# A change to a kernel

A Trainium2 kernel in raw Bass. Each change is traced through the code before it is run; then its result is given, and at the end why.

## The inputs

From the reference program:

~~~python
D_MODEL = 1024
BATCH = 1
SEQ = 256
DEPTH = 2
N_EVEN = (DEPTH + 1) // 2
N_ODD = DEPTH // 2
EPS = 1e-6
CONF_WIDTH = D_MODEL // 2
CONF_KERNEL = 31
LRU_WIDTH = D_MODEL // 2
LRU_HEADS = 8
LRU_HEAD_DIM = LRU_WIDTH // LRU_HEADS
LRU_CONV = 4
LRU_C = 8.0
AB_IN = 2 * CONF_WIDTH + 2 * LRU_WIDTH
AB_OUT = CONF_WIDTH + LRU_WIDTH
ML_HEADS = 8
ML_V_DIM = D_MODEL
ML_HEAD_V = ML_V_DIM // ML_HEADS
ML_HEAD_QK = ML_HEAD_V // 2
ML_QK_DIM = ML_HEADS * ML_HEAD_QK
ML_CHUNK = 64
ML_IN = 2 * ML_QK_DIM + 2 * ML_V_DIM + 2 * ML_HEADS
D_FF = int(math.ceil(8 * D_MODEL / 3 / 256)) * 256
GRID_W = 64
CTX_LEN = 256
N_Q_HEADS = 8
N_KV_HEADS = 2
GQA_GROUP = N_Q_HEADS // N_KV_HEADS
HEAD_DIM = 64
WINDOW = 128
ATT_BLOCK = 128
ROPE_BASE = 10000.0
Q_DIM = N_Q_HEADS * HEAD_DIM
KV_DIM = N_KV_HEADS * HEAD_DIM
SG_GROUPS = 8
SG_HEAD = 64
SG_WIDTH = SG_GROUPS * SG_HEAD
SG_CHUNK = 128
EVEN_IN = Q_DIM + 2 * KV_DIM + 2 * SG_WIDTH
EVEN_MIX = Q_DIM + SG_WIDTH
CONV_WIDTH = D_MODEL
def setup_inputs(seed=0):
    out = dict(first_inputs(seed))
    for name, value in second_inputs(seed + 1).items():
        if name != "x":
            out[name + "_2"] = value
    return out
def setup_inputs(seed=0):
    import zlib
    import numpy as np
    out = dict(_drawn_inputs(seed))
    spreads = {}
    factors = {'lru_b_a': 8.0,
     'lru_b_x': 8.0,
     'ctx_2': 6.314,
     'c_ctx_2': 2.826,
     'b_ada_2': 2.928,
     'g_norm2_2': 3.016,
     'attn_sink_2': 8.0,
     'g_sgu_2': 6.092,
     'b_spatial_2': 6.629,
     'b_router_group_2': 8.0,
     'b_router_expert_2': 8.0}
    for name, (base, spread) in spreads.items():
        noise = np.random.default_rng([zlib.crc32(name.encode()), seed]).standard_normal(out[name].shape)
        drawn = base * np.exp(spread * noise) if base else spread * noise
        out[name] = __import__('jax').numpy.asarray(drawn.astype(out[name].dtype))
    for name, factor in factors.items():
        out[name] = (out[name] * factor).astype(out[name].dtype)
    return out
~~~

## The kernel

This version passes the check below. Parts that the changes do not touch are left out, as marked.

~~~python
from contextlib import ExitStack
import concourse.bass as bass
from concourse import mybir
F32 = mybir.dt.float32
ALU = mybir.AluOpType
ACT = mybir.ActivationFunctionType
AX = mybir.AxisListType.X
P = 128
D = 1024
KT = D // P
T = 256
TT = T // P
DFF = 2816
FT = DFF // P
CH = 512
RING = 6
SLOT = KT * CH
# ... lines 18 to 20 left out
HTL = HALF // P
# ... lines 22 to 25 left out
GROUPS = 4
# ... lines 27 to 33 left out
PLACES = RING // 2 + 1
# ... lines 35 to 40 left out
MADE = 6
CAP = 64
# ... lines 43 to 49 left out
FAST = range(1, 5)
QUARTERS = 7
QW = HTL * CH // 2
DOWN_SLICES = (4, 4, 3)
# ... lines 54 to 60 stand in the diff
ADA_ROWS = (tuple((0, c) for c in range(4, 12)) + ((1, 0), (1, 1), (1, 2)), tuple((1, c) for c in range(3, 12)))
ADA_LOADS = ((), (0, 1), (2,), (3, 4), (5,), (6,))
ADA_IN_DOWN = (((7, 8), (9, 10), ()), ((7, 8), (), ()))
VEC_SIZES = [("pre_mix_g", 16), ("post_mix_g", 16), ("pre_ffn_g", 16), ("post_ffn_g", 16), ("ab_b_in", 16),
# ... lines 65 to 100 left out
class Turns:
    def __init__(self, engine):
        self.engine, self.given, self.taken = engine, {}, {}
    def give(self, instruction, sem):
        instruction.then_inc(sem, 1)
        self.given[sem] = self.given.get(sem, 0) + 1
    def take(self, sem, n=1):
        self.taken[sem] = self.taken.get(sem, 0) + n
        self.engine.wait_ge(sem, self.taken[sem])
    def skip(self, sem, n):
        self.taken[sem] = self.taken.get(sem, 0) + n
    def own(self, sem, but=0):
        if self.given[sem] > but:
            self.engine.wait_ge(sem, self.given[sem] - but)
def half(t):
    return slice(t * P, (t + 1) * P)
def build(nc, a, out):
    with ExitStack() as ctx:
        def sb(name, shape):
            return ctx.enter_context(nc.sbuf_tensor(name, shape, F32))
        def sem(name):
            return ctx.enter_context(nc.semaphore(name))
        ring = sb("ring", [P, RING, SLOT])
# ... lines 124 to 153 left out
        marks = ctx.enter_context(nc.sbuf_tensor("marks", [P, CH], mybir.dt.bfloat16))
# ... lines 155 to 157 left out
        ps = ctx.enter_context(nc.psum_tensor("ps", [P, 8, 512], F32))
# ... lines 159 to 170 left out
        def region(at, *shape, n=P):
            size = 1
            for s in shape:
                size *= s
            assert at + size <= WORK
            w = work[0:n, at:at + size]
            if len(shape) == 2:
                return w.rearrange("p (a b) -> p a b", a=shape[0])
            return w
# ... lines 180 to 200 left out
        conf_taps = ring[:, TAPS_SLOT, :].rearrange("p (n c) -> p n c", c=QUAD)
# ... lines 202 to 209 left out
        sum_tokens = sq[:].rearrange("p k t -> p (k t)").rearrange("p (j k t) -> p j k t", j=4, k=HTL)
        fifth = tmp[:].rearrange("p a t -> p (a t)")
# ... lines 212 to 218 left out
        q_m = region(0, HTL, T)
        k_m = region(1024, HTL, T)
        v_m = region(2048, TT, D)
# ... lines 222 to 227 stand in the diff
        darg = region(11312, 2, 384)
        pm = region(11312, 2, 384)
        head_rows = bd.rearrange("p a b c -> p (a b c)").rearrange("p (a b) -> p a b", a=4)
# ... lines 231 to 317 left out
        slot_loaded = [sem(f"slot{s}_loaded") for s in range(RING)]
        tiles_act = sem("tiles_for_act")
        tiles_dve = sem("tiles_for_dve")
# ... lines 321 to 334 left out
        S = {n: sem(n) for n in names}
# ... lines 336 to 354 left out
        gate_chunks, up_chunks, down_chunks, ada_chunks = ([[], []] for i in range(4))
        def ffn_chunks(l):
            def ada_chunk(i):
                ada_chunks[l].append(len(chunks))
                of, c = ADA_ROWS[l][i]
# ... lines 360 to 406 left out
        def loads_of(place, half, last, last_w=2):
# ... lines 408 to 411 left out
        def arrivals(n):
            for first in moe_first:
                if 0 <= n - first < 3 * NEXP:
                    place, half = (n - first) % RING // 2, (n - first) % 2
                    return int((n - first) // RING < loads_of(place, half, NEXP // 2 - 1))
            return n != unused
        def landed(n):
            return 16 * sum(arrivals(m) for m in range(n % RING, n + 1, RING))
# ... lines 420 to 425 left out
        SPARE_DMAS = [sum(spare_dmas(i, half) for i, _ in matrices(RING // 2, TURNING - 1)) for half in range(2)]
# ... lines 427 to 429 left out
        for l in range(2):
            for n in pair_chunks[2 * l:2 * l + 2]:
                made_by += 2
                released[n] = (S["ada_made"], made_by)
            for n in ada_chunks[l]:
# ... lines 435 to 453 stand in the diff
        h_count = []
        squares_read = []
        gate_bank = []
# ... lines 457 to 459 left out
        def _(pe):
            turn = Turns(pe)
            freed = {}
            owner = [None] * 8
            state = {"chunk": 0, "bank": 0, "stat": 0}
            mm = nc.tensor.matmul
            def open_bank(b):
                if owner[b] is not None:
                    pe.wait_ge(*owner[b])
            def close_bank(b, last, full, free, reads=1):
                turn.give(last, full)
                bank_of[full].append(b)
                freed[free] = freed.get(free, 0) + reads
                owner[b] = (free, freed[free])
            def next_bank():
                state["bank"] = (state["bank"] + 1) % 4
                open_bank(state["bank"])
                return state["bank"]
            def stat_bank():
                state["stat"] ^= 1
                open_bank(4 + state["stat"])
                return 4 + state["stat"]
            def next_chunk(n=None):
                if n is None:
                    while state["chunk"] in pair_chunks:
                        state["chunk"] += 1
                    n = state["chunk"]
                    state["chunk"] += 1
                pe.wait_ge(slot_loaded[n % RING], landed(n))
                _, nk, cols = chunks[n]
                return n, ring[:, n % RING, 0:nk * cols].rearrange("p (k c) -> p k c", k=nk)
            def release(n, full):
                released[n] = (full, turn.given[full])
# ... lines 493 to 523 left out
            def ada_group(i, rows, first=False, last=False):
# ... lines 525 to 527 left out
                for g, row in enumerate(rows):
                    done = mm(ps[QUAD * g:QUAD * g + QUAD, 7, :], one_hot(i, QUAD), row, start=first, stop=last,
                              skip_group_check=True)
# ... lines 531 to 534 left out
            def made_group(l, j):
                n = len(ADA_ROWS[l])
                rows = [made[:, q % MADE, :] for q in range(GROUPS * j, min(GROUPS * (j + 1), n))]
# ... lines 538 to 572 left out
            def first_chunk(n, w):
                banks = [next_bank() for m in range(4)]
                for k in range(KT):
                    if k == KT - 2:
                        sum_stats()
                    if n == 0 and k in START:
                        pe.wait_ge(piece_loaded[START.index(k)], START_DMAS[START.index(k)])
                        if k == START[-1]:
                            pe.wait_ge(slot_loaded[0], 16)
# ... lines 582 to 633 left out
            def halves_project():
# ... lines 635 to 637 left out
                def part(m, half_, b, at, s):
                    w, src = (w_0, w_1)[m // 4], (gin, y_conf)[half_]
                    for k in range(HTL):
                        if half_ and m == 0:
                            turn.take(S["mixed"])
                        last = mm(ps[:, b, at:at + s.stop - s.start],
                                  w[:, HTL * (1 - half_) + k, (m % 4) * P:(m % 4 + 1) * P], src[:, k, s],
                                  start=(half_ == 0 and at == 0 and k == 0), stop=(half_ == 1 and k == HTL - 1),
                                  skip_group_check=True)
# ... lines 647 to 679 left out
            def quarter_products(l, c):
# ... lines 681 to 686 left out
                def add(b, tile_of, rows, begins, first_sum=None):
                    for w in range(2):
                        if first_sum is not None:
                            pe.wait_ge(S["weights_summed"], 8 * u + first_sum + w)
# ... lines 691 to 702 left out
                low, high = h[:, 0:HTL], h[:, HTL:KT]
# ... lines 704 to 715 left out
                pe.wait_ge(S["tokens_summed"], tokens_by(l))
                add(6, summed(0), sum_tokens[:, 0], True, 1)
                pe.wait_ge(S["seeded"], seeds + 1)
                add(1, summed(1), sum_tokens[:, 1], False, 5)
                add(0, plain(HTL, 0), high[:, :, half(0)], False)
                pe.wait_ge(S["seeded"], seeds + 3)
                pe.wait_ge(S["weights_summed"], 8 * u + 4)
                add(2, plain(0, 2), sum_tokens[:, 2], False)
                add(1, summed(2), high[:, :, half(1)], False, 7)
                pe.wait_ge(S["seeded"], seeds + 4)
# ... lines 726 to 734 left out
            def down_slice(l, s):
# ... lines 736 to 738 left out
                low, high = ff[:, ks], ff[:, SECOND_K + ks.start:SECOND_K + ks.stop]
# ... lines 740 to 758 left out
                def sums_by(weights, token):
                    pe.wait_ge(S["weights_summed"], 8 * u + weights)
                    pe.wait_ge(S["tokens_summed"], tokens_by(l, s) + token)
                if s < len(DOWN_SLICES) - 1:
# ... lines 763 to 770 left out
                    pe.wait_ge(S["tokens_summed"], tokens_by(l, s) + 4)
# ... lines 772 to 775 left out
                    pe.wait_ge(S["weights_summed"], 8 * u + 8)
# ... lines 777 to 808 left out
            def ffn(l):
                ready = S["h_ready"]
                for c in (0, 5):
# ... lines 812 to 816 left out
                    for m in range(wg.shape[2] // P):
                        if c:
                            gate_bank.append(product(wg, m, h, tiles_act, S["ffn_gate_read"]))
                        product(wu, m, h, tiles_dve, S["hidden"], ready, b=None if c else (6, 0, 2, 3)[m])
                        ready = None
                    if c:
                        release(ng, tiles_dve)
                    release(nu, tiles_dve)
                    if c == 0:
                        if l:
                            ada_turned(PAIR_COPIES)
                        for fast in FAST:
                            if fast == FAST.stop - 1:
# ... lines 830 to 837 left out
                state["chunk"] = max(down_chunks[l][-1]) + 1
            ffn(0)
            seam_chunk(*next_chunk(), late=4)
            freed[S["mq"]] = HTL
            dense(h, tiles_act, S["mq"], S["h_ready"], spare=True)
            pe.wait_ge(consts_loaded, 16 * 8)
            b = stat_bank()
            for k in range(KT):
                at = QUAD * (k % GROUPS)
# ... lines 847 to 868 stand in the diff
                last = nc.tensor.transpose(ps[:, b, 8 * t:8 * t + 8], ghead[:, 0, t * P:(t + 1) * P],
                                           ident[0:8, 0:8])
            close_bank(b, last, tiles_dve, S["acol_ready"])
            turn.take(S["scans_or_norms_ready"])
            for i in range(HEADS // 2):
                b = (6, 7, 4, 5)[i]
                open_bank(b)
# ... lines 876 to 883 stand in the diff
                for i in range(2):
                    mm(ps[:, banks[i], 0:T], k_m[rows[i], n // 2, 0:P], q_m[rows[i], n // 2, :], start=True, stop=True)
                for i in range(2):
                    close_bank(banks[i], mm(ps[:, banks[i], T:T + P], k_m[rows[i], n // 2, P:T], q_m[rows[i], n // 2, P:T],
                                            start=True, stop=True), tiles_dve, S["weighted"])
            def head_squares(n):
                turn.take(S["squares"])
                return mm(ps[0:8, 5, 0:T], one_hot(n, HEADS), sq[:, n, :], start=(n == 0), stop=(n == HEADS - 1),
                          skip_group_check=True)
            def out_gate(m):
                product(gate_chunk[m // 4][1], m % 4, h, tiles_act, S["mo"])
                if m % 4 == 3:
                    release(gate_chunk[m // 4][0], tiles_act)
            turn.take(S["mq"], 8)
            pair_scores(0)
            turn.take(S["mv"], 4)
            gate_chunk = []
            for n in range(HEADS):
                turn.take(S["weighted"])
                b = 6 + n % 2
                open_bank(b)
                mm(ps[:, b, 0:T], v_m[:, 0, n * P:(n + 1) * P], pm[:, n % 2, 0:T], start=True, stop=False,
                   skip_group_check=True)
                close_bank(b, mm(ps[:, b, P:T], v_m[:, 1, n * P:(n + 1) * P], pm[:, n % 2, T:T + P],
                                 start=False, stop=True, skip_group_check=True), tiles_act, S["head_out"])
                if n == 0:
                    open_bank(4)
                mm(ps[0:8, 4, 0:T], one_hot(n, HEADS), pm[:, n % 2, 0:T], start=(n == 0), stop=False,
                   skip_group_check=True)
# ... lines 913 to 1082 left out
            def latent_project(src, l, halves=None, ready=None):
                rows = stat_bank()
# ... lines 1085 to 1110 left out
                for t in range(TT):
                    mm(ps[:, b, 128 + t:129 + t], ssum[:, half(t)], ones[:, 0:1], start=False, stop=False,
                       skip_group_check=True)
# ... lines 1114 to 1118 left out
                for t in range(TT):
                    last = mm(ps[:, b, 128 + t:129 + t], sq[:, KT - 1, half(t)], ones[:, 0:1], start=False, stop=True,
                              skip_group_check=True)
# ... lines 1122 to 1203 left out
            def add_rows(m, of_first=False, begins=False):
                rows = first_yt[m // 4][:, m % 4 * P:(m % 4 + 1) * P] if of_first else yt[:, m * P:(m + 1) * P]
# ... lines 1206 to 1209 left out
            def half_arrived(first, w, i, half, moved=False):
# ... lines 1211 to 1223 left out
                elif half == 0 or not whole:
                    done = loads_of(place, half, i, w) if known else loads_of(place, half, TURNING - 1) + i - TURNING + 1
                    pe.wait_ge(slot_loaded[n % RING], landed(n) + 16 * done)
# ... lines 1227 to 1243 left out
            def all_tokens(e_, first):
                for b in range(4, 8):
                    for s in (slice(0, T), slice(T, 2 * T)):
                        mm(ps[:, b, s], zeros[:, 0:P], zeros[:], start=(s.start == 0), stop=False,
                           skip_group_check=True)
# ... lines 1249 to 1291 left out
            def gathered_tokens(e_, first):
# ... lines 1293 to 1339 left out
                def down(i):
                    pe.wait_ge(e_["hg_ready"], i + 1)
                    for c in range(2):
# ... lines 1343 to 1347 left out
                        for k in range(HTL):
                            if in_two and k == HTL // 2:
                                half_arrived(first, 2, i, c)
                            for e in range(2):
                                at = k * PAIR + e * CAP
                                tile, to = tile_of(first, 2, i, c, e, k), ps[e * CAP:(e + 1) * CAP, c, :]
                                if kept_apart(2, i, c):
                                    to = to.rearrange("p (a b) -> p a b", a=4)
# ... lines 1356 to 1439 left out
        def _(sp):
            sp.dma_start(vec[:, 0:16], a["vec"][:, 0:16]).then_inc(first_gains, 16)
            for i, (k, end) in enumerate(zip(START, START[1:] + (KT,))):
# ... lines 1443 to 1446 left out
                sp.dma_start(ring[:, 0, k * CH:end * CH].rearrange("p (k c) -> p k c", c=CH),
                             chunks[0][0][:, k:end, :]).then_inc(piece_loaded[i] if end < KT else slot_loaded[0], 16)
            sp.wait_ge(piece_loaded[1], START_DMAS[1])
            sp.dma_start(vec[:, 16:NVEC], a["vec"][:, 16:NVEC]).then_inc(vec_loaded, 16)
            def load(n):
                if n >= RING:
                    sp.wait_ge(*released[n - RING])
                put(n)
            def put(n):
                src, nk, cols = chunks[n]
                sp.dma_start(ring[:, n % RING, 0:nk * cols].rearrange("p (k c) -> p k c", k=nk), src).then_inc(
                    slot_loaded[n % RING], 16)
            def load_experts(l):
                first, e_ = moe_first[l], E[l]
                weights = [a["w_gate"], a["w_up"], a["w_down"]]
                def load_whole(w, pair):
                    place, _ = place_of(w, pair)
                    src = weights[w][l, pair]
                    if place < RING // 2:
                        s = (first + 2 * place) % RING
                        sp.dma_start(ring[:, s:s + 2, :].rearrange("p e c -> p (e c)"), src).then_inc(slot_loaded[s], 16)
# ... lines 1468 to 1470 left out
                def load_half(w, pair, half):
                    place, _ = place_of(w, pair)
                    src = weights[w][l, pair][:, half * SLOT:(half + 1) * SLOT]
                    if place < RING // 2:
                        s = (first + 2 * place + half) % RING
                        sp.dma_start(ring[:, s, :], src).then_inc(slot_loaded[s], 16)
# ... lines 1477 to 1481 left out
                def load_quarter(quarter):
# ... lines 1483 to 1486 left out
                    sp.dma_start(dst, src).then_inc(slot_loaded[s], 16)
# ... lines 1488 to 1491 left out
                def load_last_half():
                    s = (first + RING - 1) % RING
                    for part in range(2):
                        dst, src = (t.rearrange("p (e c) -> p e c", e=2)[:, :, part * 2 * CH:(part + 1) * 2 * CH]
                                    for t in (ring[:, s, :], weights[2][l, NEXP // 2 - 1][:, SLOT:2 * SLOT]))
                        sp.dma_start(dst, src).then_inc(slot_loaded[s] if part else piece_loaded[0], 16)
                second_gate = weights[0][l, 1]
                for n in range(RING) if l else (0, 1, 5, 2, 3, 4):
                    sp.wait_ge(*released[first + n - RING])
# ... lines 1501 to 1516 left out
                def pairs(done):
# ... lines 1518 to 1546 left out
                    for n in range(first + 3 * NEXP, min(first + 3 * NEXP + RING, len(chunks))):
                        sp.wait_ge(*done((n - first) % RING // 2, NEXP // 2 - 1, 1))
# ... lines 1549 to 1574 left out
            for n in range(2, moe_first[0]):
# ... lines 1576 to 1580 left out
                    sp.wait_ge(S["lru_conv"], HTL)
                    spread_groups(rep_glu, cpad, REP, S["glu"], taps_spread)
                if n == second_out:
                    sp.dma_start(rw[:], a["router_w"]).then_inc(consts_loaded, 16)
# ... lines 1585 to 1591 stand in the diff
                            sp.dma_start(v_rows, a["v_rows"]).then_inc(vec_loaded, 16)
            load_experts(0)
            for n in range(moe_first[0] + 3 * NEXP + RING, moe_first[1]):
                load(n)
            load_experts(1)
        @block.gpsimd
        def _(pool):
            for dst, value in ((ones[:], 1.0), (bd, 0.0), (cpad[:, :, 0:CK - 1], 0.0), (cpad[:, :, CK - 1 + T:CPAD], 0.0), (rpad[:, :, 0:LK - 1], 0.0),
                               (eps[:], EPS), (zeros[:], 0.0), (marks[:], 0.0), (hot[:], 0.0)):
# ... lines 1601 to 1604 left out
            def sum_squares(square_of):
                turn.take(S["sq_sum"])
                for k in range(1, KT):
                    turn.take(S["sq_sum"])
                    if k > 1:
                        turn.own(S["pool_step"])
# ... lines 1611 to 1615 left out
            for k in range(1, KT // 2):
                pool.wait_ge(S["sq_sum"], final_squares + k + 1)
                if k > 1:
                    turn.own(S["pool_step"])
# ... lines 1620 to 1622 left out
        def _(act):
            turn = Turns(act)
            where = iter(bank_of[tiles_act])
            def A(out_, in_, f, bias=0.0, scale=1.0, **kw):
                return nc.scalar.activation(out_, in_, f, bias=bias, scale=scale, **kw)
            def tile():
                turn.take(tiles_act)
                return ps[:, next(where), :]
# ... lines 1631 to 1666 left out
            def ada_out(l, pairs, rest):
                rows = tile().rearrange("p (j g i) -> p i g j", j=CH // P, g=GROUPS)
# ... lines 1669 to 1735 left out
            def down_rows(l, name, m, t, copy_first=False):
                act.wait_ge(S["quarter_product"], product_done(slice_unit(l, 2), name))
# ... lines 1738 to 1743 left out
            def down_out(l):
                root_table()
                act.wait_ge(S["quarter_product"], product_done(slice_unit(l, 2), "P1"))
# ... lines 1747 to 1799 left out
            def quarters(l, c):
                n, u = 4 * l + c - FAST.start, unit(l, c)
                def product_of(i):
                    act.wait_ge(S["quarter_product"], QUARTERS * u + i)
# ... lines 1804 to 1806 left out
                turn.give(A(ps[:, 1, :], ps[:, 0, :], ACT.Copy), S["seeded"])
                product_of(2)
                turn.give(A(fifth, ps[:, 6, :], ACT.Copy), S["seeded"])
                product_of(3)
                turn.give(A(ps[:, 2, :], ps[:, 1, :], ACT.Copy), S["seeded"])
# ... lines 1812 to 1816 left out
                turn.give(A(ps[:, 3, :], ps[:, 2, :], ACT.Copy), S["seeded"])
# ... lines 1818 to 1825 left out
            mb = v("ml_b")
            for j in range(HTL):
                turn.take(S["scaled"])
                turn.give(A(q_m[:, j, :], q_m[:, j, :], ACT.Identity, bias=mb[:, j:j + 1]), S["mq"])
# ... lines 1830 to 1835 stand in the diff
            turn.give(A(ghead[:, 2, :], ghead[:, 2, :], ACT.Exp, scale=-1.0), achain)
            turn.own(achain)
# ... lines 1838 to 1843 stand in the diff
            for n in range(HEADS):
                num = tile()
                turn.give(A(sq[:, n, :], num[:, 0:T], ACT.Square), S["squares"])
                turn.give(A(y_m[:, n, :], num[:, 0:T], ACT.Identity, scale=v("head_g")[:, n:n + 1]), S["head_out"])
# ... lines 1848 to 1856 left out
            turn.give(A(kraw[:, 0, :], tile()[:, 0:T], ACT.Copy), S["att_copied"])
# ... lines 1858 to 1862 left out
            for k in range(KT):
                turn.take(S["h_scaled"])
                turn.give(A(h[:, k, :], h[:, k, :], ACT.Identity, bias=ada[:, 0, k, 0:1]), S["h_ready"])
            turn.take(S["scaled"])
            turn.give(A(kraw[:, 1, :], kraw[:, 1, :], ACT.Identity, bias=key_shift), S["att_copied"])
            turn.give(A(v_a[:], tile().rearrange("p (a b) -> p a b", a=4), ACT.Copy), S["att_copied"])
            for j in range(HTL):
                turn.give(A(q_a[:, j, :], tile()[:, 0:T], ACT.Copy, scale=0.125), S["att_copied"])
# ... lines 1871 to 1924 left out
            def experts(l):
# ... lines 1926 to 1956 left out
                with act.If(most > CAP):
                    A(last_square, x[:, KT - 1, :], ACT.Square).then_inc(e_["all_root"], 1)
                    act.wait_ge(e_["row_full"], 1)
                    A(root[:], ps[:, 2, 0:T], ACT.Sqrt, bias=eps[:], scale=1.0 / D).then_inc(e_["all_root"], 1)
                    with act.Fori(0, NEXP // 2) as i:
                        for e in range(2):
                            act.wait_ge(e_["row_full"], 2 * i + e + 2)
                            A(gb[:, e, :], ps[:, 3, 0:T], ACT.Copy).then_inc(e_["row_copied"], 1)
# ... lines 1965 to 1967 left out
                    A(small[:, 62:63], eps[:], ACT.Copy).then_inc(S["sorted_in"], 2 * BLOCKS)
                with act.Else():
# ... lines 1970 to 1972 left out
                    def rows_out(i):
                        to = first_yt if isinstance(i, int) and i == 0 else (yt[:, 0:CH], yt[:, CH:D])
                        act.wait_ge(e_["half_done"], i + 1)
                        A(to[0], ps[:, 0, :], ACT.Copy).then_inc(e_["yt_ready"], 1)
                        act.wait_ge(e_["down_done"], i + 1)
                        A(to[1], ps[:, 1, :], ACT.Copy).then_inc(e_["yt_ready"], 1)
# ... lines 1979 to 2006 left out
        def _(dve):
# ... lines 2008 to 2011 left out
            def step(instruction, signal=vchain):
                turn.give(instruction, signal)
                turn.own(signal)
            def tile():
                turn.take(tiles_dve)
                return ps[:, next(where), :]
# ... lines 2018 to 2027 left out
            def add_down(m, t, final):
                to, rows = ssum[:, half(t)], sq[:, :, half(t)]
# ... lines 2030 to 2083 left out
                    turn.give(V.tensor_tensor(h[:, k, :], u[:, k, :], rstd[:], ALU.mult), S["h_ready"])
# ... lines 2085 to 2112 left out
            def ada_part(n, part, rows):
                slot = ring[:, n % RING, :].rearrange("p (k c) -> p k c", k=KT)
                if part == 0:
                    dve.wait_ge(slot_loaded[n % RING], landed(n))
# ... lines 2117 to 2125 left out
            def pair_part(l, i, part):
                ada_part(pair_chunks[2 * l + i], part, pair_rows[2 * i:2 * i + 2])
# ... lines 2128 to 2137 left out
            for j in range(HTL):
                at = slice(j * GROUPS * ROUNDS, (j + 1) * GROUPS * ROUNDS)
                make_taps(conf_taps[:, at, :], v("conf_w")[:, at]).then_inc(slot_loaded[TAPS_SLOT], 4)
# ... lines 2141 to 2173 left out
            low, high = h[:, 0:HTL], h[:, HTL:KT]
            def sum_rows(j):
                if j == 0:
                    out_, in0, in1 = sum_tokens[:, 0], low[:, :, half(1)], low[:, :, half(0)]
                elif j == 1:
                    out_, in0, in1 = sum_tokens[:, 1], high[:, :, half(1)], sum_tokens[:, 0]
                elif j == 2:
                    out_, in0, in1 = sum_tokens[:, 2], high[:, :, half(1)], low[:, :, half(1)]
                else:
                    out_, in0, in1 = sum_tokens[:, 3], high[:, :, half(0)], sum_tokens[:, 1]
                step(V.tensor_tensor(out_, in0, in1, ALU.subtract), S["tokens_summed"])
            def blocks_of(l, c, w):
                n = (gate_chunks, up_chunks)[w][l][c]
                slot = ring[:, n % RING, :].rearrange("p (k c) -> p k c", k=KT)
                return [[slot[:, HTL * k:HTL * (k + 1), m * CH // 2:(m + 1) * CH // 2] for k in range(2)] for m in range(2)]
            def weights_plus(l, c):
                u = unit(l, c)
                for w, chunk_of in enumerate((gate_chunks, up_chunks)):
                    at = chunk_of[l][c]
                    dve.wait_ge(slot_loaded[at % RING], landed(at))
                    if c > FAST.start and w == 0:
                        dve.wait_ge(S["quarter_product"], product_done(u - 1, "P5"))
                    blocks = blocks_of(l, c, w)
                    turn.give(V.tensor_tensor(sum_weights[w][0], blocks[1][0], blocks[1][1], ALU.add), S["weights_summed"])
            def weights_less(l, c):
                u = unit(l, c)
                for w in range(2):
                    dve.wait_ge(S["weights_summed"], 8 * u + 1 + w)
                    blocks = blocks_of(l, c, w)
                    turn.give(V.tensor_tensor(blocks[1][0], blocks[0][0], blocks[1][0], ALU.subtract), S["weights_summed"])
            def weights_second(l, c):
                if c > FAST.start:
                    dve.wait_ge(S["quarter_product"], product_done(unit(l, c) - 1, "P6"))
                for w in range(2):
                    blocks = blocks_of(l, c, w)
                    turn.give(V.tensor_tensor(sum_weights[w][1], sum_weights[w][0], blocks[0][0], ALU.subtract), S["weights_summed"])
            def weights_fourth(l, c):
                u = unit(l, c)
                if c > FAST.start:
                    dve.wait_ge(S["quarter_product"], product_done(u - 1, "P3"))
                for w in range(2):
                    dve.wait_ge(S["weights_summed"], 8 * u + 5 + w)
                    blocks = blocks_of(l, c, w)
                    turn.give(V.tensor_tensor(sum_weights[w][2], blocks[0][1], sum_weights[w][1], ALU.subtract), S["weights_summed"])
            def down_tokens(l, s):
                u, nk = slice_unit(l, s), DOWN_SLICES[s]
                ks = slice(HTL * s, HTL * s + nk)
                low, high = ff[:, ks], ff[:, SECOND_K + ks.start:SECOND_K + ks.stop]
                to = [sum_tokens[:, j, 0:nk] for j in range(4)]
# ... lines 2223 to 2226 left out
                for j, (in0, in1, read_by) in enumerate(parts):
                    dve.wait_ge(S["quarter_product"], product_done(u - 1, read_by))
                    step(V.tensor_tensor(to[j], in0, in1, ALU.subtract), S["tokens_summed"])
            def down_blocks(l, s, w):
                nk = DOWN_SLICES[s]
                at, to = 2 * w, min(2 * w + 2, nk)
                blocks = []
                for n in down_chunks[l][s]:
                    slot = ring[:, n % RING, 0:2 * nk * CH].rearrange("p (k c) -> p k c", k=2 * nk)
                    blocks.append((slot[:, at:to], slot[:, nk + at:nk + to]))
                return blocks, [t[:, 0:to - at] for t in down_sums[w]]
            def down_plus(l, s):
                n = down_chunks[l][s][1]
                dve.wait_ge(slot_loaded[n % RING], landed(n))
                dve.wait_ge(S["quarter_product"], product_done(slice_unit(l, s) - 1, "P5"))
                for w in range(2):
                    (_, (w21, w22)), sums = down_blocks(l, s, w)
                    turn.give(V.tensor_tensor(sums[0], w21, w22, ALU.add), S["weights_summed"])
            def down_second(l, s):
                n, u = down_chunks[l][s][0], slice_unit(l, s)
                dve.wait_ge(slot_loaded[n % RING], landed(n))
                dve.wait_ge(S["quarter_product"], product_done(u - 1, "P6"))
                for w in range(2):
                    dve.wait_ge(S["weights_summed"], 8 * u + 1 + w)
                    ((w11, _), _), sums = down_blocks(l, s, w)
                    turn.give(V.tensor_tensor(sums[1], sums[0], w11, ALU.subtract), S["weights_summed"])
# ... lines 2253 to 2255 left out
                    turn.give(V.tensor_tensor(w21, w11, w21, ALU.subtract), S["weights_summed"])
            def down_fourth(l, s):
                u = slice_unit(l, s)
                dve.wait_ge(S["quarter_product"], product_done(u - 1, "P3"))
                for w in range(2):
                    dve.wait_ge(S["weights_summed"], 8 * u + 3 + w)
                    ((_, w12), _), sums = down_blocks(l, s, w)
                    turn.give(V.tensor_tensor(sums[2], w12, sums[1], ALU.subtract), S["weights_summed"])
            def join_down(l):
                u = slice_unit(l, 2)
                banks = {name: ps[:, b, :] for name, b in DOWN_BANKS.items()}
                def join(name, sums):
                    dve.wait_ge(S["quarter_product"], product_done(u - 1, name))
                    step(V.tensor_tensor(banks[name], banks[name], sums, ALU.add), S["quarters_joined"])
                dve.wait_ge(S["seeded"], seeds_before(l, FAST.stop) + 1)
                join("P2", first_sums)
                dve.wait_ge(S["quarter_product"], product_done(u, "P6"))
                step(V.tensor_tensor(second_sums, banks["P6"], first_sums, ALU.add))
                dve.wait_ge(S["quarter_product"], product_done(u, "P7"))
                step(V.tensor_tensor(third_sums, banks["P7"], second_sums, ALU.add))
# ... lines 2276 to 2285 left out
            def join_quarters(l, c):
                dve.wait_ge(S["quarter_product"], product_done(unit(l, c), "P3"))
                dve.wait_ge(S["seeded"], seeds_before(l, c) + 4)
# ... lines 2289 to 2299 left out
            def modulations(l):
                bias = v("b_ada").rearrange("p (l m) -> p l m", l=2)
# ... lines 2302 to 2311 left out
                step(V.tensor_scalar(hc[:, k, :], hc[:, k, :], ada[:, 0, k, 1:2], None, ALU.add), S["h_ready"])
            def ffn(l):
# ... lines 2314 to 2369 left out
                hidden(FAST.stop * HTL + 1)
# ... lines 2371 to 2392 left out
                join_down(l)
                if l:
                    post_norm(gain("post_ffn_g", l))
            ffn(0)
# ... lines 2397 to 2409 stand in the diff
            turn.take(S["small_exps"])
            step(stt(ghead[:, 1, :], ghead[:, 1, :], 0.0, ghead[:, 2, :], ALU.min, ALU.subtract))
            step(V.tensor_tensor_scan(ghead[:, 3, :], ghead[:, 1, :], zeros[0:8, 0:T], 0.0, ALU.add, ALU.add))
            step(V.tensor_tensor(ghead[:, 0, :], ghead[:, 0, :], ghead[:, 3, :], ALU.subtract), S["scans_or_norms_ready"])
# ... lines 2414 to 2421 stand in the diff
                for n in (2 * i, 2 * i + 1):
                    at = (n % 2) * T
                    if n > 1:
                        turn.take(S["decays"])
                    step(stt(darg[:, n % 2, 0:T], big[:, at:at + T], acol[:, 0, n:n + 1], tri,
# ... lines 2427 to 2434 stand in the diff
                step(V.tensor_tensor(y_m[:, n, :], y_m[:, n, :], so[:, n, :], ALU.mult))
            for n in range(HEADS):
# ... lines 2437 to 2444 stand in the diff
            step(stt(ghead[:, 0, :], ghead[:, 0, :], EPS, ghead[:, 0, :], ALU.mult, ALU.mult))
            step(V.tensor_scalar(ghead[:, 0, :], ghead[:, 0, :], 1e-30, None, ALU.max))
            step(stt(ghead[:, 1, :], tile()[0:8, 0:T], 1.0 / P, ghead[:, 0, :], ALU.mult, ALU.add), S["sums_read"])
# ... lines 2448 to 2773 left out
        def _(sp):
            for k in range(2, KT + 2, 2):
                sp.wait_ge(S["h_ready"], h_count[0] - KT + k)
# ... lines 2777 to 2804 left out
        both = np.zeros((P, P), f32)
# ... lines 2806 to 2830 left out
def kernel(**inputs):
# ... lines 2832 to 2890 left out
    rows = dict(router_b=np.concatenate([g["b_router_group_2"], g["b_router_expert_2"]], 1).reshape(-1))
# ... lines 2892 to 2915 left out
~~~

## The check

Each version is built for the chip and then run in the instruction-level simulator with its race detector on. The run must end, and the outputs must be finite and agree with the reference within bounds. A version can fail by a data race, a semaphore race, a deadlock, NaN or inf, wrong values, a read of memory that it has not written, or a refusal by the build. The simulator fills memory that was never written with NaN and refuses most reads of bytes that still belong to an earlier tile. The race detector takes semaphore waits and drains, with what follows from them, as order. Queue order serves between TensorE's matmuls and transposes, except in the row-tile case below; on another engine it does not order a compute instruction's write after an earlier compute instruction's read, whatever the distance. It also counts as data races, when nothing orders them, two engines on one PSUM bank and 32-partition quadrant, reads included; two matmuls from different row tiles of one tiling mode into one bank and quadrant; and two Pool instructions in which different Q7 cores both read or both write the same 16 partitions, the cores being counted from each operand's start partition. A wait on an engine's compute instruction covers its earlier compute instructions. Most reads of SBUF or PSUM bytes last written under another tensor's name are refused, padding included.

## Change 1, to the kernel above

~~~diff
--- before.py
+++ after.py
@@ -54,7 +54,8 @@
 SECOND_K = FT // 2
 UNITS = len(FAST) + len(DOWN_SLICES)
 ORDERS = dict(gate=("P1", "P5", "P6", "P2", "P7", "P3", "P4"), down=("P6", "P7", "P5", "P4", "P1", "P2", "P3"),
-              last=("P1", "P6", "P7", "P2", "P4", "P5", "P3"))
+              last=("P1", "P6", "P7", "P2", "P4", "P5", "P3"), values=("P1", "P5", "P2", "P6", "P7", "P4", "P3"))
+VALUE_UNIT = UNITS
 DOWN_BANKS = dict(P1=1, P2=2, P3=6, P4=0, P5=3, P6=5, P7=4)
 PAIRS = ((0, 1), (2, 3))
 PAIR_PLACES = (0, 512, 5248, 5760)
@@ -222,6 +223,8 @@
         so = region(4096, KT, T)
         v_rows = region(4096, D)
         y_m = region(6144, KT, T)
+        value_sums = region(6144, HTL, CH)
+        value_bias = region(5120, 2, CH)
         dexp = region(8192, HEADS, 384)
         gate_sums = region(11312, T)
         acol = region(11296, TT, 8)
@@ -435,19 +438,20 @@
                 made_by += 1
                 released[n] = (S["ada_made"], made_by)
         def unit(l, c):
-            return UNITS * l + c - FAST.start
+            return UNITS * l + (l > 0) + c - FAST.start
         def slice_unit(l, s):
-            return UNITS * l + len(FAST) + s
+            return UNITS * l + (l > 0) + len(FAST) + s
         def product_done(u, name):
-            s = u % UNITS - len(FAST)
-            order = ORDERS["gate" if s < 0 else "last" if s == len(DOWN_SLICES) - 1 else "down"]
+            s = (u - (u > VALUE_UNIT)) % UNITS - len(FAST)
+            order = ORDERS["values" if u == VALUE_UNIT else "gate" if s < 0 else "last" if s == len(DOWN_SLICES) - 1 else "down"]
             return QUARTERS * u + order.index(name) + 1
         def seeds_before(l, c):
-            return (4 * len(FAST) + 1) * l + 4 * (c - FAST.start)
+            return (4 * len(FAST) + 1) * l + 4 * (l > 0) + 4 * (c - FAST.start)
         def joins_before(l, c):
             return (len(FAST) + 4) * l + c - FAST.start
         def tokens_by(l, s=-1):
-            return 4 * (len(DOWN_SLICES) + 1) * l + 4 * (s + 1)
+            return 4 * (len(DOWN_SLICES) + 1) * l + 4 * (l > 0) + 4 * (s + 1)
+        VALUE_SEEDS, VALUE_TOKENS = 4 * len(FAST) + 1, 4 * (len(DOWN_SLICES) + 1)
         def masks_by(pair):
             return 2 + 2 * pair if isinstance(pair, int) and pair <= BLOCKS else pair + 2 + BLOCKS
         bank_of = {tiles_act: [], tiles_dve: []}
@@ -847,22 +851,41 @@
                 last = mm(ps[at:at + QUAD, b, 0:T], gw[:, k, :], h[:, k, :], start=(k < GROUPS), stop=(k >= KT - GROUPS),
                           skip_group_check=True)
             close_bank(b, last, tiles_dve, S["gates_tok"])
-            def values(w, c, t):
-                b = next_bank()
-                for k in range(KT):
-                    last = mm(ps[:, b, :], h[:, k, t * P:(t + 1) * P], w[:, k, :], start=(k == 0), stop=(k == KT - 1))
-                close_bank(b, last, tiles_dve, S["mv"])
-            n, w = next_chunk()
-            values(w, 0, 0)
+            (n0, w0), (n1, w1) = next_chunk(), next_chunk()
+            value_weights = {"P1": w0[:, 0:HTL], "P2": w0[:, HTL:KT], "P4": w1[:, HTL:KT], "P7": w1[:, 0:HTL]}
+            def values(name, b, rows, begins=False):
+                w = value_weights.get(name, value_sums)
+                for k in range(HTL):
+                    last = mm(ps[:, b, :], rows[:, k, :], w[:, k, :], start=(begins and k == 0), stop=(k == HTL - 1),
+                              skip_group_check=True)
+                turn.give(last, S["quarter_product"])
+            low, high = h[:, 0:HTL], h[:, HTL:KT]
+            def begun(b):
+                open_bank(b)
+                mm(ps[:, b, :], marks[:, 0:P], marks[:], start=True, stop=True)
+            open_bank(0)
+            begun(1)
+            values("P1", 0, low[:, :, half(0)], True)
+            for b in (2, 3):
+                begun(b)
+            open_bank(6)
+            pe.wait_ge(S["tokens_summed"], VALUE_TOKENS + 1)
+            pe.wait_ge(S["weights_summed"], 8 * VALUE_UNIT + 2)
+            values("P5", 6, sum_tokens[:, 0], True)
+            owner[6] = (S["seeded"], VALUE_SEEDS + 2)
             turn.take(S["gates_tok"])
             b = stat_bank()
             for g in range(2):
                 last = mm(ps[0:8, b, g * T:(g + 1) * T], cst("gate_fold")[:, 8 * g:8 * g + 8], gate_sums, start=True, stop=True)
             close_bank(b, last, tiles_dve, S["gates_head"])
-            values(w, 0, 1)
-            release(n, tiles_dve)
-            n, w = next_chunk()
-            values(w, 1, 0)
+            pe.wait_ge(S["seeded"], VALUE_SEEDS + 1)
+            values("P2", 0, high[:, :, half(0)])
+            pe.wait_ge(S["tokens_summed"], VALUE_TOKENS + 2)
+            pe.wait_ge(S["weights_summed"], 8 * VALUE_UNIT + 6)
+            values("P6", 1, sum_tokens[:, 1])
+            pe.wait_ge(S["seeded"], VALUE_SEEDS + 3)
+            pe.wait_ge(S["tokens_summed"], VALUE_TOKENS + 4)
+            values("P7", 2, sum_tokens[:, 2])
             turn.take(S["scans_or_norms_ready"])
             b = stat_bank()
             for t in range(TT):
@@ -876,8 +899,14 @@
                 mm(ps[:, b, 0:T], sel8[:, 2 * i, :], head_rows[:, 2, :], start=True, stop=True)
                 close_bank(b, mm(ps[:, b, T:2 * T], sel8[:, 2 * i + 1, :], head_rows[:, 2, :], start=True, stop=True),
                            tiles_dve, S["exponents"], reads=2)
-            values(w, 1, 1)
-            release(n, tiles_dve)
+            pe.wait_ge(S["seeded"], VALUE_SEEDS + 4)
+            values("P4", 3, sum_tokens[:, 3])
+            pe.wait_ge(S["weights_summed"], 8 * VALUE_UNIT + 8)
+            values("P3", 1, high[:, :, half(1)])
+            release(n0, S["quarter_product"])
+            release(n1, S["quarter_product"])
+            for i, b in enumerate((0, 2, 3, 1)):
+                owner[b] = (S["mv"], i + 1)
             def pair_scores(n):
                 banks = [next_bank() for i in range(2)]
                 rows = [slice(64 * i, 64 * i + 64) for i in range(2)]
@@ -1585,7 +1614,7 @@
                 load(n)
                 for l in range(2):
                     if n == max(down_chunks[l][-1]) + 6:
-                        sp.wait_ge(S["quarter_product"], UNITS * QUARTERS * (l + 1))
+                        sp.wait_ge(S["quarter_product"], QUARTERS * (slice_unit(l, len(DOWN_SLICES) - 1) + 1))
                         sp.dma_start(spare[:, FRONT], a["spare_front"]).then_inc(consts_loaded, 16)
                         sp.dma_start(spare[:, BACK], a["spare_back"]).then_inc(consts_loaded, 16)
                         if l == 0:
@@ -1830,6 +1859,11 @@
             for j in range(HTL):
                 turn.give(A(k_m[:, j, :], tile()[:, 0:T], ACT.Identity, bias=lamt[:, 20 + j:21 + j], scale=0.125),
                           S["mq"])
+            def value_seed(name, to, b):
+                act.wait_ge(S["quarter_product"], product_done(VALUE_UNIT, name))
+                turn.give(A(to, ps[:, b, :], ACT.Copy), S["seeded"])
+            value_seed("P1", ps[:, 1, :], 0)
+            value_seed("P5", fifth, 6)
             def out_gate(j):
                 turn.give(A(so[:, j, :], tile()[:, 0:T], ACT.Sigmoid, bias=mb[:, 8 + j:9 + j]), S["mo"])
             turn.take(S["small_args"])
@@ -1838,6 +1872,8 @@
             turn.give(A(ghead[:, 2, :], ghead[:, 2, :], ACT.Ln, bias=1.0), S["small_exps"])
             turn.take(S["small_args"])
             turn.give(A(ghead[:, 3, :], ghead[:, 3, :], ACT.Exp, scale=-1.0), S["small_exps"])
+            value_seed("P6", ps[:, 2, :], 1)
+            value_seed("P7", ps[:, 3, :], 2)
             for n in range(HEADS):
                 turn.take(S["exponents"])
                 turn.give(A(dexp[:, n, :], darg[:, n % 2, :], ACT.Exp, scale=-1.0), S["decays"])
@@ -2397,13 +2433,33 @@
             down_seam(gain("post_ffn_g", 0))
             normed(q_m)
             dve.wait_ge(consts_loaded, 16 * 8)
+            turn.own(S["h_ready"])
+            for j in range(4):
+                sum_rows(j)
+            n0 = max(down_chunks[0][-1]) + 4
+            value_blocks = []
+            for n in (n0, n0 + 1):
+                slot = ring[:, n % RING, :].rearrange("p (k c) -> p k c", k=KT)
+                value_blocks.append([[slot[:, HTL * k + i:HTL * k + i + 2] for k in range(2)] for i in (0, 2)])
+            def value_step(out_of, in0_of, in1_of, op):
+                for i in range(2):
+                    blocks = [value_blocks[c][i] for c in range(2)]
+                    sums = value_sums[:, 2 * i:2 * i + 2]
+                    out_, in0, in1 = [of(blocks, sums) for of in (out_of, in0_of, in1_of)]
+                    turn.give(V.tensor_tensor(out_, in0, in1, op), S["weights_summed"])
+            for n in (n0, n0 + 1):
+                dve.wait_ge(slot_loaded[n % RING], landed(n))
+            value_step(lambda w, s: s, lambda w, s: w[1][0], lambda w, s: w[1][1], ALU.add)
             pair_part(1, 0, 0)
-            pair_part(1, 0, 1)
             step(V.tensor_copy(gate_sums, tile()[:, 0:T]), S["gates_tok"])
+            dve.wait_ge(S["weights_summed"], 8 * VALUE_UNIT + 2)
+            value_step(lambda w, s: w[1][0], lambda w, s: w[0][0], lambda w, s: w[1][0], ALU.subtract)
             dve.wait_ge(vec_loaded, 32)
-            def value_out(c, t):
-                turn.give(V.tensor_tensor(v_m[:, t, c * CH:(c + 1) * CH], tile(), v_rows[:, c * CH:(c + 1) * CH], ALU.add), S["mv"])
-            value_out(0, 0)
+            def value_out(c, t, b, bias):
+                step(V.tensor_tensor(v_m[:, t, c * CH:(c + 1) * CH], ps[:, b, :], bias, ALU.add), S["mv"])
+            dve.wait_ge(S["quarter_product"], product_done(VALUE_UNIT, "P5"))
+            dve.wait_ge(S["weights_summed"], 8 * VALUE_UNIT + 4)
+            value_step(lambda w, s: s, lambda w, s: s, lambda w, s: w[0][0], ALU.subtract)
             step(V.tensor_tensor(ghead[:, 0:2, :], tile()[0:8].rearrange("p (a b) -> p a b", a=2),
                                  v("gate_bias")[0:HEADS].unsqueeze(2).to_broadcast([HEADS, 2, T]), ALU.add), S["gates_head"])
             step(stt(ghead[:, 2, :], ghead[:, 1, :], -1.0, ghead[:, 1, :], ALU.mult, ALU.max), S["small_args"])
@@ -2414,8 +2470,14 @@
             step(V.tensor_tensor_scan(ghead[:, 2, :], ghead[:, 0, :], ghead[:, 0, :], 0.0, ALU.max, ALU.max),
                  S["scans_or_norms_ready"])
             step(V.tensor_tensor(ghead[:, 3, :], ghead[:, 3, :], ghead[:, 2, :], ALU.add), S["small_args"])
-            value_out(0, 1)
-            value_out(1, 0)
+            dve.wait_ge(S["quarter_product"], product_done(VALUE_UNIT, "P6"))
+            dve.wait_ge(S["weights_summed"], 8 * VALUE_UNIT + 6)
+            value_step(lambda w, s: s, lambda w, s: w[0][1], lambda w, s: s, ALU.subtract)
+            dve.wait_ge(S["quarter_product"], product_done(VALUE_UNIT, "P2"))
+            dve.wait_ge(S["seeded"], VALUE_SEEDS + 2)
+            value_out(0, 0, 0, v_rows[:, 0:CH])
+            for c in range(2):
+                step(V.tensor_tensor(value_bias[:, c, :], fifth, v_rows[:, c * CH:(c + 1) * CH], ALU.add))
             step(V.tensor_copy(acol[:], tile()[:, 0:16].rearrange("p (a b) -> p a b", a=TT)), S["acol_ready"])
             for i in range(HEADS // 2):
                 big = tile()
@@ -2427,8 +2489,14 @@
                              ALU.subtract, ALU.max))
                     step(stt(darg[:, n % 2, T:T + P], big[:, at + P:at + T], acol[:, 1, n:n + 1], tri[:, 0:P],
                              ALU.subtract, ALU.max), S["exponents"])
+                if i == 1:
+                    dve.wait_ge(S["seeded"], VALUE_SEEDS + 4)
+                    value_out(1, 1, 2, value_bias[:, 1, :])
             turn.take(S["decays"], 2)
-            value_out(1, 1)
+            dve.wait_ge(S["quarter_product"], product_done(VALUE_UNIT, "P4"))
+            value_out(1, 0, 3, v_rows[:, CH:2 * CH])
+            dve.wait_ge(S["quarter_product"], product_done(VALUE_UNIT, "P3"))
+            value_out(0, 1, 1, value_bias[:, 0, :])
             def gated_head(n):
                 turn.take(S["head_out"])
                 turn.take(S["mo"])
@@ -2437,8 +2505,8 @@
                 step(V.tensor_tensor(pm[:, n % 2, :], tile()[:, 0:384], dexp[:, n, :], ALU.mult), S["weighted"])
                 if n > 2:
                     gated_head(n - 3)
-                if n in (3, 5):
-                    pair_part(1, 1, n // 4)
+                if n in (1, 3, 5):
+                    pair_part(1, n > 1, n != 3)
             turn.take(S["den_read"])
             turn.take(S["small_exps"])
             step(V.tensor_tensor(ghead[:, 0, :], ghead[:, 0, :], ghead[:, 3, :], ALU.max))
~~~

### Trace

1. Hunks in order.
- ORDERS gains "values"; VALUE_UNIT = 7.
- Regions: `value_sums` is work 6144..8192 (under `y_m`); `value_bias` is work 5120..6144 (under the top of `so`, above `v_rows`).
- Counters: `unit`, `slice_unit`, `product_done`, `seeds_before` and `tokens_by` shift for l=1.
- PE: four full value products become seven half-K products in banks 0, 1, 2, 3, 6, counted on `quarter_product`.
- SP: the wait before the spare loads is rewritten.
- Act: four seeds P1, P5, P6, P7.
- DVE: token sums, four weight steps, `value_out` with explicit banks and biases. `pair_part(1, 0, 1)` moves into the head loop at n=1.

2. Is the algebra right? Let A11=low0, A12=high0, A21=low1, A22=high1, w0=(B11,B21), w1=(B12,B22). `sum_rows` gives A21-A11, A22-A21+A11, A22-A21 and A12-A22+A21-A11. `value_step` gives s=B12+B22, then w1 low=B11-B12, then s=B12+B22-B11, then s=B21-B12-B22+B11.
- Bank 0: P1+P2 = A11B11+A12B21, stored by `value_out(0, 0, 0, ...)`.
- Bank 1 after P6: U=A11(B12+B22)+(A22-A21)(B12+B22-B11).
- Bank 2: U+P7=A11B12+A11B22+(A22-A21)B22. Adding P5=(A21-A11)(B12+B22) leaves A21B12+A22B22, which is c=1, t=1.
- Bank 3: U+P7+P4=A11B12+A12B22, which is c=1, t=0.
- Bank 1: U+P3+P5=A21B11+A22B21, which is c=0, t=1.

All four match the `value_out` arguments, and P5 enters through `value_bias` exactly for banks 1 and 2.

3. Do the counters agree? Layer 0 has units 0..6, so 49 products; the value unit ends at 56, and `unit(1,1)`=8 starts there. PE issues P1, P5, P2, P6, P7, P4, P3, the order in ORDERS. For u=14, (14-1)%7-4=2 selects "last", correct. Weights: four steps of two give 8, so 8*8=64 is the next base. Seeds: 17+4=21=`seeds_before(1,1)`. Tokens: 16+4=20=`tokens_by(1)`. The SP wait is 7*7=49 for l=0, as before, and 7*15=105 for l=1.

4. Do seeds survive accumulation? `begun(b)` multiplies zero `marks` over 128 partitions and 512 columns with start=True, so the written bits are set. The Trainium skill's PSUM page says a ScalarE write leaves the bits alone and that a later matmul without the first flag adds where they are set. P6, P7, P4 and P3 pass begins=False. `begun(1)` precedes P1, which Act awaits; `begun(2)` and `begun(3)` precede P6. P2 follows P1 in bank 0 with bits set.

5. PSUM conflicts, bank by bank.
- Bank 0: Act reads after P1; P2 waits `VALUE_SEEDS + 1`; DVE reads after P2.
- Bank 1: Act writes as seed 1, P6 follows that wait; Act reads as seed 3, and P3 comes after the PE wait for seed 3; DVE waits P3.
- Bank 2: Act writes as seed 3, P7 waits it; Act reads as seed 4; DVE waits seed 4 before `value_out(1, 1, 2, ...)`.
- Bank 3: Act writes as seed 4, P4 waits it; DVE waits P4.
- Bank 6: Act reads as seed 2, and `owner[6] = (S["seeded"], VALUE_SEEDS + 2)` guards its reopening for the exponents.

Reopening 0, 2, 3, 1 waits `mv` 1..4; the DVE order is banks 0, 2, 3, 1. The first opening of 0 and 1 waits the `mq` reads that `close_bank` recorded in `dense`, and that of 2 and 3 the `scaled` reads that it recorded in `seam_chunk`. Four `next_bank` calls vanish, a whole cycle of the rotation, so its state is unchanged.

6. DVE hazards on weights. The less step waits +2, so the sum's read of w1 low is over. The second waits P5 and +4, the fourth P6 and +6. PE: P5 waits 2, P6 waits 6 (covering w1 low for P7), P3 waits 8. P2 and P4 use w0 high and w1 high, which nothing rewrites. Both chunks are released on product 56, and P3 awaited weight step 8, so the DVE reads are over before the reload.

7. Does `so`, `y_m` or `sq` overwrite something live? `so` is written from `out_gate` products, issued after PE `turn.take(S["mv"], 4)`; all `value_bias` and `v_rows` reads precede. `y_m` and `sq` squares come from head products, later than P3 and P4. `value_bias` starts at 5120, exactly where `v_rows` ends, so the DMA does not meet it. `value_bias` is written with `step` and read afterwards; `fifth` is read after seed 2. PAIR_PLACES also holds 5248; its buffer is not printed. The passing order already had pair parts at n=3 and 5 while `so` was live, which argues against that buffer being work, without proving it.

8. Are earlier accesses finished when `sum_rows` writes `sq`? `turn.own(S["h_ready"])` waits this engine's own latest such increment and covers earlier DVE instructions. Whether Act also raised `h_ready` earlier is in left-out lines; the printed Act gives stand in the later attention part. The stat readers of `sq` precede the rstd that `normed(q_m)` uses, though its body is left out.

9. Deadlock walk. Act: `mq`, seeds 1 and 2, small args, seeds 3 and 4, decays. PE: P1, P5 (needs DVE sums), gates_head, P2, P6, then seed 3. Seed 3 stands after the second `small_args`, which DVE gives needing only gates_head and Act's exps. DVE reaches its P5 wait after the gate_sums copy, so PE's `gates_tok` is met; the second step then frees P6. Next P7, the scans, acol and exponents. DVE value_out at i=1 needs seed 4, which needs P7, already issued. Decays follow seed 4 on Act. P4 and P3 follow the exponents on PE, and DVE reads them after the loop. No cycle among printed lines. DVE tiles are gates_tok, gates_head, acol, exponents on both sides.

10. Chunks. PE takes two successive non-pair chunks; DVE names `max(down_chunks[0][-1]) + 4` and +5. With the seam and dense chunks that leaves one pair chunk before them; the list is left out. Does the late `pair_part(1, 0, 1)` starve the ring? A pair chunk at max+3 blocks only the load of max+9 and those behind it, beyond the two gate chunks unless another chunk intervenes. The exact place is unseen. Its part order (0,0), (0,1), (1,0), (1,1) is preserved: n=1 gives (False, True), n=3 (True, False), n=5 (True, True).

11. Operand legality: `value_out` takes one PSUM and one SBUF input; Act writes fp32 to PSUM; all outputs are 512 columns wide, one bank.

12. Weighing: no fault was found in the printed lines. The riskiest access is Act's read of bank 1 against P3 rewriting it, closed by `pe.wait_ge(S["seeded"], VALUE_SEEDS + 3)`. Left over are the ring release of the first pair chunk and unseen users of the work bytes. A pass is expected.

Verdict before the run: it passes the check (chance of passing: 77 in 100).

### Result

The version passed the check. It also gave the right result on a Trainium2 chip.

## Why change 1 passed

A near version failed with a data race:

~~~text
PsumBankConflict: PSUM bank conflict (core 0): Activation WRITE(ps) and the earlier PE WRITE(ps) both use PSUM bank 1, partitions 0-31, and nothing orders them: the earlier instruction is PE instruction #1409 and engine Activation is only synchronized with PE instructions through #1408.
Prior Instruction I-1744 :  PE Matmult wait:S[mq]>=8 out=[dt.float32@ps_set+512:[[4096, 128], [1, 512]]] in=[dt.bfloat16@marks_set:[[512, 128], [1, 512]], dt.bfloat16@marks_set:[[512, 128], [1, 128]]] start_tensor_calc=True stop_tensor_calc=True tile_size=(128, 128) tile_position=(0, 0) 
[cut]
~~~

From that version to this one:

~~~diff
--- before.py
+++ after.py
@@ -865,6 +865,7 @@
                 mm(ps[:, b, :], marks[:, 0:P], marks[:], start=True, stop=True)
             open_bank(0)
+            begun(1)
             values("P1", 0, low[:, :, half(0)], True)
-            for b in (1, 2, 3):
+            for b in (2, 3):
                 begun(b)
             open_bank(6)
~~~

The easiest place to break is bank 1's zero-fill. `begun(1)` makes TensorE write all of bank 1, and Act then seeds it with `value_seed("P1", ps[:, 1, :], 0)`. Act's only relevant wait is `product_done(VALUE_UNIT, "P1")`. By the check's rule, a wait on an engine's compute instruction covers that engine's earlier compute instructions, not its later ones. In this version `begun(1)` stands before `values("P1", 0, ...)`, so the wait for P1 also covers the fill.

The near version ran P1 first and filled banks 1, 2 and 3 afterwards. Its message names an Activation write and PE instruction #1409, a matmul over `marks` into bank 1, with Act synchronized only through #1408. So #1409 is the fill of bank 1, and #1408 is likely the last matmul of P1. The message does not name the Act instruction; the seed of bank 1 is the likely one.

The PSUM page also makes this a hazard on the chip: two engines accessing one bank and quadrant at the same time raise `PSUM_COLLISION`. The fill is also needed to set the written bits, since Act's writes do not.

Banks 2 and 3 may be filled after P1: their seeds wait for P6 and P7, which TensorE issues later than both fills. The run on the chip gave the right result.

The trace in hindsight. Step 4 decided it: in "`begun(1)` precedes P1, which Act awaits; `begun(2)` and `begun(3)` precede P6", the first half is exactly the order that the near version lacked. Step 12 ranked the P3 rewrite of bank 1 as riskiest; that is closed by the seed waits, but the run's evidence points at the earlier access to the same bank.

The recount holds: value unit 7 ends at product 56, weights at 64, seeds at 21, tokens at 20, and the last l=1 product is 105. Steps 7, 8 and 10 leaned on left-out lines (the pair buffers, `normed`, the chunk list); the pass settles those doubts for this check.

To carry over. When an engine seeds a PSUM bank that TensorE first fills to set the written bits, check that the fill is issued before the very matmul whose semaphore the seeding engine waits for, bank by bank.
